# A change to a kernel

A Trainium2 kernel in raw Bass. Each change is traced through the code before it is run; then its result is given, and at the end why.

## The inputs

From the reference program:

~~~python
D_MODEL = 1024
BATCH = 1
SEQ = 256
DEPTH = 1
DEC_BATCH = 1
DEC_SEQ = 64
PAST_LEN = 128
CHUNK = 64
GLA_HEADS = 4
GLA_DK = D_MODEL // 2 // GLA_HEADS
GLA_DV = D_MODEL // GLA_HEADS
GLA_RANK = 16
GLA_GATE_NORM = 16.0
GLA_NORM_EPS = 1e-5
RWKV_HEAD = 64
RWKV_DIM = D_MODEL
RWKV_HEADS = RWKV_DIM // RWKV_HEAD
RWKV_W_RANK = 64
RWKV_A_RANK = 64
RWKV_G_RANK = 128
RWKV_GN_EPS = 64e-5
SSM_INNER = 2 * D_MODEL
SSM_HEADDIM = 64
SSM_HEADS = SSM_INNER // SSM_HEADDIM
SSM_GROUPS = 4
SSM_STATE = 128
SSM_CONV = 4
SSM_CONV_DIM = SSM_INNER + 2 * SSM_GROUPS * SSM_STATE
SSM_NORM_EPS = 1e-5
N_EXPERTS = 64
TOP_K = 8
N_EXPERT_GROUPS = 8
TOPK_GROUPS = 4
D_EXPERT = D_MODEL // 4
D_SHARED = D_EXPERT
ROUTED_SCALE = 2.5
MOE_BLOCK = 256
DN_ALPHA = (2.0 * DEPTH) ** 0.25
DN_BETA = (8.0 * DEPTH) ** -0.25
LN_EPS = 1e-5
N_GATE = 3 * D_MODEL
GLA_PROJ = 2 * GLA_HEADS * GLA_DK + 2 * GLA_HEADS * GLA_DV + GLA_RANK
SSM_PROJ = SSM_INNER + SSM_CONV_DIM + SSM_HEADS
~~~

The reference program's inputs, by name, type and shape:

~~~text
x_prompt: float32 [1, 256, 1024]
x_sample: float32 [1, 64, 1024]
state_gla: float32 [1, 1, 4, 128, 256]
state_rwkv: float32 [1, 1, 16, 64, 64]
state_rwkv_shift: float32 [1, 1, 1, 3328]
state_ssm: float32 [1, 1, 32, 64, 128]
state_ssm_conv: float32 [1, 1, 3, 3072]
ln_in_g: float32 [1024]
ln_in_b: float32 [1024]
w_in: float32 [1, 1024, 14640]
gla_wa2: float32 [1, 16, 512]
gla_ba: float32 [1, 512]
gla_norm_g: float32 [1, 256]
gla_wo: float32 [1, 1024, 1024]
rwkv_mu: float32 [1, 3328]
rwkv_w0: float32 [1, 1024]
rwkv_w2: float32 [1, 64, 1024]
rwkv_a0: float32 [1, 1024]
rwkv_a2: float32 [1, 64, 1024]
rwkv_g2: float32 [1, 128, 1024]
rwkv_k_k: float32 [1, 1024]
rwkv_k_a: float32 [1, 1024]
rwkv_r_k: float32 [1, 16, 64]
rwkv_ln_g: float32 [1, 1024]
rwkv_ln_b: float32 [1, 1024]
rwkv_wo: float32 [1, 1024, 1024]
ssm_conv_w: float32 [1, 4, 3072]
ssm_conv_b: float32 [1, 3072]
ssm_dt_bias: float32 [1, 32]
ssm_a_log: float32 [1, 32]
ssm_d: float32 [1, 32]
ssm_norm_g: float32 [1, 2048]
ssm_wo: float32 [1, 2048, 1024]
w_out: float32 [1, 1024, 1024]
ln1_g: float32 [1, 1024]
ln1_b: float32 [1, 1024]
w_router: float32 [1, 1024, 64]
router_bias: float32 [1, 64]
exp_w1: float32 [1, 64, 1024, 256]
exp_w3: float32 [1, 64, 1024, 256]
exp_w2: float32 [1, 64, 256, 1024]
sh_w1: float32 [1, 1024, 256]
sh_w3: float32 [1, 1024, 256]
sh_w2: float32 [1, 256, 1024]
ln2_g: float32 [1, 1024]
ln2_b: float32 [1, 1024]
~~~

## The kernel

This version passes the check below. Parts that the changes do not touch are left out, as marked.

~~~python
import concourse.bass as bass
from concourse import mybir
from contextlib import ExitStack, contextmanager
FP32 = mybir.dt.float32
I32 = mybir.dt.int32
ALU = mybir.AluOpType
ACT = mybir.ActivationFunctionType
AX = mybir.AxisListType
D = 1024
KT = D // 128
NTOK = 320
TT3 = 3
L = 64
NCH = NTOK // L
NPC = NCH - 1
HIST = 3
# ... lines 17 to 23 left out
NT = 115
# ... lines 25 to 36 left out
V_BA, V_GNG, V_CW, V_CB, V_SNG, V_DSK, V_DTB, V_ALOG, V_TOK8 = 82, 86, 88, 184, 208, 224, 240, 241, 242
NV = 245
C_ID, C_ONE, C_BLK, C_M2, C_ML, C_E, C_RST, C_LH, C_PM, C_SEL, C_TRI, C_IOTA = (
    0, 128, 256, 384, 512, 576, 640, 1152, 1280, 1296, 1328, 1456)
NC = 1456 + NTOK
DECAY = 0.6065306597126334
GLA_SCALE = 128 ** -0.5
# ... lines 44 to 49 stand in the diff
STEP_ORDER = (0, 2, 1, 3)
MERGE_BANKS = ((0, 1, 2, 2), (3, 5, 4, 4))
def hybrid_layer(nc, io):
    ctx = ExitStack()
    with ctx:
        sems = {}
        def sem(name):
            if name not in sems:
                sems[name] = ctx.enter_context(nc.semaphore(name))
            return sems[name]
        ut = nc.dram_tensor("projected", (NT, 128, NCH, CW), FP32, kind="Internal").ap()
        slots = nc.dram_tensor("expert_rows", (SLOTS, D), FP32, kind="Internal").ap()
        PS = ctx.enter_context(nc.psum_tensor("PS", [128, 8, 512], FP32))
        def sb(name, *shape):
            return ctx.enter_context(nc.sbuf_tensor(name, [128, *shape], FP32))
        CON = sb("constants", NC)
        VEC = sb("feature_vectors", NV)
        HISTS = sb("history", NT, 2, HIST)
        H0 = sb("h0", TT3, D)
        H0T = sb("h0T", KT, NTOK)
        REGION = sb("region", 53100 - (NC + NV + NT * 6 + TT3 * D + KT * NTOK))
        ID, ONE, BLK = (CON[:, c:c + 128] for c in (C_ID, C_ONE, C_BLK))
        M2, ML, E = CON[:, C_M2:C_M2 + 128], CON[:, C_ML:C_ML + 64], CON[:, C_E:C_E + 64]
        LH, PM, SEL, TRI = (CON[:, a:a + n] for a, n in ((C_LH, 128), (C_PM, 16), (C_SEL, 32), (C_TRI, 128)))
        at = [0]
# ... lines 75 to 79 left out
        def take(*shape):
            n = size(shape)
            v = REGION[:, at[0]:at[0] + n]
            at[0] += n
            return shaped(v, *shape)
        def shaped(v, *shape):
            names = "abcd"[:len(shape)]
            if len(shape) <= 1:
                return v
            return v.rearrange(f"p ({' '.join(names)}) -> p {' '.join(names)}",
                               **{k: s for k, s in zip(names[1:], shape[1:])})
# ... lines 91 to 94 left out
        def head(ap, h):
            return ap[64 * h:64 * h + 64]
        def half(ap, h):
            return ap[64 * h:64 * h + 64, :, 64 * h:64 * h + 64]
        def bank(b, *shape, n=512):
            return shaped(PS[:, b, 0:n], *shape)
# ... lines 101 to 106 left out
        mixer_base = at[0]
        UR, US = take(26, L + 1), take(26, L)
        LOW, GS = take(L), take(L)
        (WS, AS, CS, GP, G, GI, KK, SQ, K2, KA, TA, BQ, BV, YS) = (take(8, L) for _ in range(14))
        AR = take(8, 2, L)
        BIN, KIN, BTOK, KTOK, TT = (take(8, L) for _ in range(5))
        VS, XS, SAS, SS = (take(8, L) for _ in range(4))
        PSK = take(2, 8, L)
# ... lines 115 to 121 stand in the diff
        UX, UZ, UM = take(24, CW), take(16, L), take(L)
        XC, TMP2, XS_, XD = take(24, L), take(12, L), take(16, L), take(16, L)
        XTBD, XDBD, XEBD = take(16, 128), take(16, 128), take(16, 128)
# ... lines 125 to 130 left out
        at[0] = mixer_base
        UG, UA, WA2 = take(24, L), take(L), take(512)
        T4, AB4, LB4, CS4, EG, EI, EE, QD, KI, KE, SCT, RG4 = (take(4, L) for _ in range(12))
        VT, KET, SG, O8, SQO, RR = take(8, 128), take(4, 128), take(4, 256), take(8, L), take(8, L), take(8, L)
        mixer_end = at[0]
# ... lines 136 to 161 stand in the diff
            x = XC[:, k]
            for i in range(4):
                e.tensor_tensor(tmp if i else x, UX[:, k, i:i + L], vec(V_CW + 24 * i + k.start, n, L), ALU.mult)
                e.drain()
                if i:
# ... lines 167 to 181 stand in the diff
            more = e.value_load(FLAG[0:1, 0:1], min_val=0, max_val=1)
            with e.If(more > 0):
                yield
        LNB = shaped(REGION[:, mixer_base:mixer_base + 2 * D], 2, D)
        BN = shaped(REGION[:, mixer_base + 2 * D:mixer_base + 2 * D + 36], 3, 2, 6)
        MV = shaped(REGION[:, mixer_base + 2 * D + 36:mixer_base + 2 * D + 42], 3, 2)
        RS = REGION[:, mixer_base + 2 * D + 42:mixer_base + 2 * D + 45]
# ... lines 189 to 195 left out
        def _(sp):
# ... lines 197 to 199 left out
                sp.dma_start(LNB[:, k, :], io['lnv'][k:k + 1, :].to_broadcast([128, D])).then_inc(sem("ln_in"), 16)
# ... lines 201 to 228 left out
            def state_out(s):
                sp.wait_ge(sem("rw_state"), NPC + 1 + s)
                sp.dma_start(io['out_rwkv'][s], SS).then_inc(sem("state_out"), 16)
                sp.wait_ge(sem("state_out"), 16 * (s + 1))
# ... lines 233 to 242 stand in the diff
            fill_weights(NPC, range(RING))
            state_out(0)
            sp.dma_start(SS, io['st_rwkv']).then_inc(sem("state_in"), 16)
# ... lines 246 to 249 left out
            def dt_rows(c):
                sp.wait_ge(sem("rows_free"), c + 1)
                sp.dma_start(UM, ut[T_MISC, :, c, HIST:CW]).then_inc(sem("rows_in"), 16)
# ... lines 253 to 306 left out
                sp.dma_start(UA, ut[T_MISC, :, c, HIST:CW]).then_inc(sem("rows_in"), 16)
                sp.wait_ge(sem("gate_silu"), c + NCH)
                sp.dma_start(UG, ut[T_GLA:T_GLA + 24, :, c, HIST:CW].rearrange("t p w -> p t w")).then_inc(sem("rows_in"), 16)
# ... lines 310 to 330 left out
                sp.dma_start(LN1[:, k, :], io['lnv'][2 + k:3 + k, :].to_broadcast([128, D])).then_inc(sem("ln_in"), 16)
# ... lines 332 to 356 left out
            merge_weights(7, (1,))
# ... lines 358 to 397 stand in the diff
                sp.dma_start(io['out_y'][t, 0:w], ACC[0:w, t, :]).then_inc(sem("y_out"), 16)
            sp.wait_ge(sem("y_out"), 16 * TT3)
        @block.tensor
        def _(pe):
            mm, turned = nc.tensor.matmul, nc.tensor.transpose
            def project(m, i):
                n = m * RING + i
                pe.wait_ge(sem(f"weights_in{i}"), (m + 1) * 16)
# ... lines 406 to 412 left out
                pe.wait_ge(sem("h_ready"), t + 1)
# ... lines 414 to 422 left out
            full = dict(start=True, stop=True)
            def heads(out, lhs, rhs, **kw):
                for j in range(8):
                    for h in range(2):
                        last = mm(head(out(j), h), head(lhs(j), h), head(rhs(j), h), **kw)
                return last
            def heads_onto(out, lhs, rhs, first, end):
                for j in range(8):
                    for h in range(2):
                        last = mm(head(out(j), h), head(lhs(j), h), head(rhs(j), h), start=first and j == 0, stop=end,
                                  skip_group_check=True)
# ... lines 434 to 451 left out
            def rwkv(c, ahead):
# ... lines 453 to 472 left out
                for r in range(6):
# ... lines 474 to 482 left out
                    cols = slice(0, 1) if r == 0 else slice(0, 2) if r < 4 else slice(1, 2)
# ... lines 484 to 503 left out
                if c == NPC:
# ... lines 505 to 532 stand in the diff
            for c in range(NPC):
# ... lines 534 to 605 left out
                pe.wait_ge(sem("rows_in"), one * 32 + 16 * NCH)
# ... lines 607 to 676 left out
            def w_out(t):
# ... lines 678 to 682 left out
                last.then_inc(sem("w_out_done"), 1)
            def route(t):
                w = 128 if t < 2 else 64
                pe.wait_ge(sem("h_ready"), TT3 + t + 1)
# ... lines 687 to 689 left out
                pe.wait_ge(sem("h0T_ready"), TT3 + t + 1)
# ... lines 691 to 695 left out
            route(0)
# ... lines 697 to 704 stand in the diff
                for k in range(KT):
                    last = mm(PS[:, 4 + f, 0:NTOK], w13[:, k, f * 128:f * 128 + 128], H0T[:, k, :],
                              start=(k == 0), stop=(k == KT - 1))
            last.then_inc(sem("shared_hid"), 1)
            pe.wait_ge(sem("chosen"), 1)
            for t in range(TT3):
                for u in range(t + 1):
                    last = mm(PS[:, 3, t * NE:t * NE + NE], TRI if u == t else ONE, CHO[:, u, :], start=(u == 0), stop=(u == t))
            for u in range(TT3):
# ... lines 714 to 720 stand in the diff
                for h in range(2):
                    for f in range(2):
                        last = mm(PS[0:w, 4 + 2 * (t % 2) + h, :], SHID[:, f, t * 128:t * 128 + w],
                                  w2[:, f, h * 512:h * 512 + 512], start=(f == 0), stop=(f == 1))
                last.then_inc(sem("shared_out"), 1)
            pe.drain().then_inc(sem("shared_used"), 1)
# ... lines 727 to 753 stand in the diff
                pe.wait_ge(sem("hid_ready"), n + 1)
# ... lines 755 to 796 stand in the diff
                return nc.scalar.activation(out, in_, f, **kw)
            def root(x, asked, n, done):
                act.wait_ge(sem(asked), n)
                a_(x, x, ACT.Sqrt)
                act.drain().then_inc(sem(done), 1)
            for t in range(TT3):
# ... lines 803 to 806 left out
                a_(H0T[:, :, t * 128:t * 128 + w], src[:, :, 0:w], ACT.Copy).then_inc(sem("h0T_ready"), 1)
            act.wait_ge(sem("vectors_in"), 32)
            act.wait_ge(sem("stage_zero"), 1)
            for i in range(RING):
                nc.scalar.sem_inc(sem(f"store_done{i}"), 16)
# ... lines 812 to 959 left out
                act.wait_ge(sem("rows_in"), one * 32 + 16 * NCH)
# ... lines 961 to 1012 left out
            def x_step(n):
                act.wait_ge(sem("x_half"), n + 1)
                a_(XE[:, 0:4], bank(0, 4, 128), ACT.Copy)
                act.drain().then_inc(sem("x_left"), 1)
            def silu_step(n):
                act.wait_ge(sem("hid_done"), n + 1)
# ... lines 1019 to 1024 left out
            def y_step(n, p):
                act.wait_ge(sem("pair_done"), n + 1)
                act.wait_ge(sem("rows_out"), n + 1)
                a_(Y[:, p, 512:D], PS[:, 6, :], ACT.Copy, scale=GA[:, p:p + 1])
                act.drain().then_inc(sem("y_right"), 1)
            def steady(n, p, more=True):
                silu_step(n)
                if more:
                    x_step(n + 1)
# ... lines 1034 to 1053 stand in the diff
                return dve.tensor_tensor(out, a, b, op)
            def ts(out, a, s1, s2, op0, op1=None):
                return dve.tensor_scalar(out, a, s1, s2, op0, op1) if op1 is not None else \
                    dve.tensor_scalar(out, a, s1, s2, op0)
# ... lines 1058 to 1060 left out
            def layer_norm(X, t, g, b, n_ln, BN=BN, MV=MV, RS=RS, w=128, eps=1e-5):
                X, BN, MV, RS, g, b = X[0:w], BN[0:w], MV[0:w], RS[0:w], g[0:w], b[0:w]
                for k in range(2):
                    dve.bn_stats(BN[:, t, k, :], X[:, t, k * 512:k * 512 + 512])
                dve.drain()
                dve.bn_aggr(MV[:, t, :], BN[:, t, :, :].rearrange("p a b -> p (a b)"))
                dve.drain()
                ts(RS[:, t:t + 1], MV[:, t, 1:2], eps, None, add)
                dve.drain()
                dve.reciprocal(RS[:, t:t + 1], RS[:, t:t + 1])
                dve.drain().then_inc(sem("ln_var"), 1)
                dve.wait_ge(sem("ln_rstd"), n_ln)
                ts(X[:, t, :], X[:, t, :], MV[:, t, 0:1], RS[:, t:t + 1], sub, mul)
                dve.drain()
                tt(X[:, t, :], X[:, t, :], g, mul)
                dve.drain()
                tt(X[:, t, :], X[:, t, :], b, add)
                return dve.drain()
            dve.memset(STG, 0.0)
            dve.drain().then_inc(sem("stage_zero"), 1)
            dve.wait_ge(sem("ln_in"), 32)
# ... lines 1082 to 1084 left out
                layer_norm(H0, t, LNB[:, 0, :], LNB[:, 1, :], t + 1).then_inc(sem("h_ready"), 1)
# ... lines 1086 to 1131 left out
            def rwkv(c, late, ahead):
                one = c + 1
# ... lines 1134 to 1140 stand in the diff
                dve.tensor_copy(GLAST, G[:, :, L - 1])
# ... lines 1142 to 1158 left out
                for rd in range(5):
# ... lines 1160 to 1168 left out
                    else:
                        nc.vector.sem_inc(sem("rw_lv"), 1)
# ... lines 1171 to 1175 left out
                        front_sums(c + 1)
# ... lines 1177 to 1206 stand in the diff
            front_sums(0)
# ... lines 1208 to 1226 left out
                dve.wait_ge(sem("rows_in"), c * 16 + 16)
# ... lines 1228 to 1393 left out
            dve.wait_ge(sem("ln_in"), 64)
# ... lines 1395 to 1398 left out
            def h1(t):
                w = 128 if t < 2 else 64
# ... lines 1401 to 1407 stand in the diff
                dve.drain()
                dve.tensor_reduce(CNT, out, AX.X, add)
# ... lines 1410 to 1459 left out
            route(0)
# ... lines 1461 to 1475 stand in the diff
            dve.drain()
            ts(CNT, CNT, float(CAP), None, ALU.is_gt)
# ... lines 1478 to 1480 left out
            for t in range(TT3):
# ... lines 1482 to 1485 left out
                nc.vector.sem_inc(sem("shared_free"), 1)
            nc.vector.sem_inc(sem("y_left"), 1)
            nc.vector.sem_inc(sem("y_right"), 1)
            nc.vector.sem_inc(sem("rows_out"), 2)
            def onehot(m, p, b):
                for t in range(TT3):
                    for i in range(2):
# ... lines 1493 to 1506 stand in the diff
                tt(HID, SIL, PS[:, 2, 256:512], mul)
                dve.drain().then_inc(sem("hid_ready"), 1)
            def y_step(n, p):
                dve.wait_ge(sem("pair_done"), n + 1)
                ts(Y[:, p, 0:512], PS[:, 5, :], GA[:, p:p + 1], None, mul)
                dve.drain().then_inc(sem("y_left"), 1)
# ... lines 1513 to 1545 stand in the diff
            nc.gpsimd.sem_inc(sem("ss_free_pool"), 1)
            nc.gpsimd.sem_inc(sem("rows_free"), 1)
            r, k, v = US[:, 0:8, :], US[:, 8:16, :], US[:, 16:24, :]
            ptt, mul, add, sub = pool.tensor_tensor, ALU.mult, ALU.add, ALU.subtract
# ... lines 1550 to 1607 left out
            def ssm(c, ahead=True, sample=False):
# ... lines 1609 to 1611 left out
                if ahead:
# ... lines 1613 to 1620 left out
                    nc.gpsimd.sem_inc(sem("ss_free_pool"), 1)
            with pool.Fori(0, NPC - 1) as c:
                ssm(c)
            nc.gpsimd.sem_inc(sem("last_rows"), 1)
            ssm(NPC - 1, True, True)
            nc.gpsimd.sem_inc(sem("last_rows"), 1)
# ... lines 1627 to 1629 left out
                pool.memset(x, 0.0)
# ... lines 1631 to 1657 stand in the diff
    return w.reshape(k // 128, 128, n // ncol, ncol).transpose(2, 1, 0, 3)
# ... lines 1659 to 1705 left out
    for at, name in ((V_MU, 'rwkv_mu'), (V_W0, 'rwkv_w0'), (V_A0, 'rwkv_a0'), (V_KK, 'rwkv_k_k'), (V_KA, 'rwkv_k_a'),
                     (V_RK, 'rwkv_r_k'), (V_LNG, 'rwkv_ln_g'), (V_LNB, 'rwkv_ln_b'), (V_BA, 'gla_ba'),
                     (V_GNG, 'gla_norm_g'), (V_CB, 'ssm_conv_b'), (V_SNG, 'ssm_norm_g')):
# ... lines 1709 to 1756 left out
def kernel(**inputs):
# ... lines 1758 to 1763 left out
    io = {k: nc.dram_tensor(k, v.shape, _mybir.dt.from_np(v.dtype), kind="ExternalInput").ap() for k, v in a.items()}
    for n, s in _OUTS:
        io['out_' + n] = nc.dram_tensor('out_' + n, s, _mybir.dt.float32, kind="ExternalOutput").ap()
# ... lines 1767 to 1770 left out
    rw = r['out_rwkv'].reshape(2, 2, 64, 8, 64).transpose(0, 3, 1, 4, 2).reshape(2, 16, 64, 64)
# ... lines 1772 to 1779 left out
~~~

## The check

Each version is built for the chip and then run in the instruction-level simulator with its race detector on. The run must end, and the outputs must be finite and agree with the reference within bounds. A version can fail by a data race, a semaphore race, a deadlock, NaN or inf, wrong values, a read of memory that it has not written, or a refusal by the build. The simulator fills memory that was never written with NaN and refuses most reads of bytes that still belong to an earlier tile. The race detector takes semaphore waits and drains, with what follows from them, as order. Queue order serves between TensorE's matmuls and transposes, except in the row-tile case below; on another engine it does not order a compute instruction's write after an earlier compute instruction's read, whatever the distance. It also counts as data races, when nothing orders them, two engines on one PSUM bank and 32-partition quadrant, reads included; two matmuls from different row tiles of one tiling mode into one bank and quadrant; and two Pool instructions in which different Q7 cores both read or both write the same 16 partitions, the cores being counted from each operand's start partition. A wait on an engine's compute instruction covers its earlier compute instructions. Most reads of SBUF or PSUM bytes last written under another tensor's name are refused, padding included.

## Change 1, to the kernel above

~~~diff
--- before.py
+++ after.py
@@ -44,6 +44,8 @@
 ALPHA = 2.0 ** 0.25
 NE, TOPK, NG, DE = 64, 8, 8, 256
 CAP = 64
+NP = NE // 2
+SENT = NP - 2
 NBLK = NTOK // CAP
 SLOTS = NTOK * TOPK
 MIX_ORDER = (0, 2, 3, 1)
@@ -115,7 +117,7 @@
         SB, SK = take(8, 2, L), take(8, 2, L)
         PTT = take(8, 2, L)
         SHO, GLAST, GSL = take(26), take(8), take(L)
-        GATE, BVL, RN = take(8, L), take(8, L), take(8, L)
+        GATE, BVL, RN, ZERO = take(8, L), take(8, L), take(8, L), take(D)
         assert at[0] <= REGION.shape[1], at[0]
         LORA, G2 = (OT[:, 16:].rearrange("p a b -> p (a b)")[:, k * D:k * D + D] for k in range(2))
         at[0] = mixer_base
@@ -136,26 +138,33 @@
         at[0] = mixer_base
         GT = take(24, NCH, L)
         GTF = GT.rearrange("p t c w -> p t (c w)")
-        EW = shaped(REGION[:, 0:24576], 2, 12288)
-        W13 = [shaped(EW[:, p, 0:8192], 2, 4096) for p in range(2)]
-        W2 = [shaped(EW[:, p, 8192:12288], 2, 2048) for p in range(2)]
+        slot = [[REGION[:, (2 * r + i) * 6144:(2 * r + i) * 6144 + 6144] for i in range(2)] for r in range(3)]
+        W13 = [[v[:, 0:4096] for v in pair] for pair in slot]
+        W2 = [[v[:, 4096:6144] for v in pair] for pair in slot]
+        ROWS = [shaped(REGION[:, (24576 if k < 3 else 0) + k % 3 * 4096:][:, 0:4096], 4, D) for k in range(6)]
+        assert mixer_base + 24 * NTOK <= mixer_end
         at[0] = mixer_end
-        assert mixer_base + 24 * NTOK <= mixer_end and 24576 <= mixer_end
-        WRT, RB, SCO, CHO, PLACE, TIE3 = take(KT, NE), take(NE), take(3, NE), take(3, NE), take(3, NE), take(3, NE)
+        MG, MTMP, WOUT = take(8, NTOK), take(2, NTOK), take(KT, D)
+        assert at[0] <= 36864
+        at[0] = 36864
+        OH, XE, Y, ACC = take(2, 3, 128), take(KT, 128), take(2, D), take(3, D)
+        PLACE, INFO, SIL, GA = take(3, NE), take(3, 2 * NE), take(256), take(2)
+        TKI, BN2, MV2, RS2, NM2 = take(2), take(3, 2, 6), take(3, 2), take(3), take(3)
+        CNT, FLAGW = take(1), take(1)
+        BN1, MV1, RS1 = BN2, MV2, RS2
+        assert at[0] <= REGION.shape[1], at[0]
+        LN1 = Y
+        at[0] = 36864
+        WRT, RB, SCO, CHO, TIE3 = take(KT, NE), take(NE), take(3, NE), take(3, NE), take(3, NE)
         SBI, TIE, TIE2, TRK, GTE, CTOT = (take(NE) for _ in range(6))
-        TOP, GSC, GM, CNT, FLAGW = take(NG, 8), take(8), take(8), take(1), take(1)
-        INFO, OH, XE = take(3, 2 * NE), take(2, 3, 128), take(KT, 128)
-        SIL, HID, HIDT, SHID, GA = take(256), take(256), take(2, 128), take(2, NTOK), take(2)
-        LN1, BN1, MV1, RS1 = take(2, D), take(3, 2, 6), take(3, 2), take(3)
-        late = at[0]
-        MG, MTMP, WOUT = take(8, NTOK), take(2, NTOK), take(KT, D)
-        assert at[0] <= REGION.shape[1], at[0]
-        at[0] = late
-        Y, ACC, LN2, BN2, MV2, RS2 = take(2, D), take(3, D), take(2, D), take(3, 2, 6), take(3, 2), take(3)
-        assert at[0] <= REGION.shape[1], at[0]
+        TOP, GSC, GM = take(NG, 8), take(8), take(8)
+        assert at[0] <= 36864 + 768 + 1024
+        HF = HISTS.rearrange("p a b c -> p (a b c)")
+        HID, HIDT = HF[:, 0:256], shaped(HF[:, 256:512], 2, 128)
+        HT = H0T.rearrange("p a b -> p (a b)")
+        SHID, LN2 = shaped(HT[:, 0:2 * NTOK], 2, NTOK), shaped(HT[:, 0:2 * D], 2, D)
         IDX = ctx.enter_context(nc.sbuf_tensor("row_index", [128, 2], I32))
         FLAG = ctx.enter_context(nc.sbuf_tensor("overflow", [128, 1], I32))
-        ROWS = shaped(REGION[:, 0:24576], TT3, TOPK, D)
         SKIP = 4096
         def convolve(e, k, tmp):
             n = k.stop - k.start
@@ -167,15 +176,19 @@
                     e.tensor_tensor(x, x, tmp, ALU.add)
                     e.drain()
             e.tensor_tensor(x, x, vec(V_CB + k.start, n, L), ALU.add)
-        def sum_rows(e, t, w, cols):
-            rw = ROWS[0:w, t, :, cols]
-            for k in (4, 2, 1):
-                e.tensor_tensor(rw[:, 0:k], rw[:, 0:k], rw[:, k:2 * k], ALU.add)
-                e.drain()
+        def sum_rows(e, k, cols):
+            t, w = k // 2, 128 if k < 4 else 64
+            rw = ROWS[k][0:w, :, cols]
+            e.tensor_tensor(rw[:, 0:2], rw[:, 0:2], rw[:, 2:4], ALU.add)
+            e.drain()
+            e.tensor_tensor(rw[:, 0], rw[:, 0], rw[:, 1], ALU.add)
+            e.drain()
             e.tensor_tensor(ACC[0:w, t, cols], ACC[0:w, t, cols], rw[:, 0], ALU.add)
             return e.drain()
         def mixer_loads(q):
             return (NT + RING - 1 - q) // RING + 8
+        DOWN_IN = ("weights_in3", "gates_in0", "gates_in1")
+        DOWN_BASE = (16 * mixer_loads(3), 192, 192)
         @contextmanager
         def overflow(e):
             e.wait_ge(sem("flag"), 1)
@@ -233,10 +246,15 @@
             def shift_out(s):
                 sp.wait_ge(sem("last_rows"), 1 + s)
                 sp.dma_start(io['out_shift'][s], SHO).then_inc(sem("last_rows_out"), 16)
+            def clear_rows(c):
+                for a in range(5 * c, 5 * c + 5):
+                    sp.dma_start(slots[a * 128:a * 128 + 128, :], ZERO).then_inc(sem("slots_zero"), 16)
             chunk_rows(0)
             for c in range(NPC - 1):
                 chunk_rows(c + 1)
                 fill_weights(c, range(FILL))
+                clear_rows(c)
+            sp.wait_ge(sem("slots_zero"), 16 * (SLOTS // 128))
             shift_out(0)
             chunk_rows(NPC)
             fill_weights(NPC - 1, range(FILL))
@@ -358,40 +376,51 @@
             sp.dma_start(WRT, io['w_router']).then_inc(sem("router_in"), 16)
             sp.dma_start(RB, io['router_bias'].to_broadcast([128, NE])).then_inc(sem("router_in"), 16)
             sp.wait_ge(sem("merged"), 8)
-            sp.dma_start(W13[1][:, 1, :], io['moe_w'][NE, :, 0:4096]).then_inc(sem("shared_in"), 16)
-            sp.dma_start(W2[1][:, 1, :], io['moe_w'][NE, :, 4096:6144]).then_inc(sem("shared_in"), 16)
-            def up_weights(e, p, i):
-                sp.dma_start(W13[p][:, i, :], io['moe_w'][e, :, 0:4096]).then_inc(sem(f"weights_in{p}"), 16)
-            def down_weights(e, p, i):
-                sp.dma_start(W2[p][:, i, :], io['moe_w'][e, :, 4096:6144]).then_inc(sem(f"weights_in{2 + p}"), 16)
-            for e in range(4):
+            sp.dma_start(slot[1][1], io['moe_w'][NE, :, :]).then_inc(sem("shared_in"), 16)
+            def up_weights(e, r, i):
+                sp.dma_start(W13[r][i], io['moe_w'][e, :, 0:4096]).then_inc(sem(f"weights_in{r}"), 16)
+            def down_weights(e, r, i):
+                sp.dma_start(W2[r][i], io['moe_w'][e, :, 4096:6144]).then_inc(sem(DOWN_IN[r]), 16)
+            for e in (0, 1, 2, 4, 5, 3):
+                if e == 4:
+                    sp.wait_ge(sem("w_out_done"), TT3)
                 if e == 3:
-                    sp.wait_ge(sem("w_out_done"), TT3)
-                    for k in range(2):
-                        sp.dma_start(LN2[:, k, :], io['lnv'][4 + k:5 + k, :].to_broadcast([128, D])).then_inc(sem("ln_in"), 16)
                     sp.wait_ge(sem("shared_used"), 1)
                 up_weights(e, e // 2, e % 2)
                 down_weights(e, e // 2, e % 2)
-            with sp.Fori(1, NE // 4) as m:
-                for p in range(2):
-                    sp.wait_ge(sem("hid_done"), m * 2 + (p - 1))
-                    for i in range(2):
-                        up_weights(m * 4 + (2 * p + i), p, i)
-                    sp.wait_ge(sem("pair_done"), m * 2 + (p - 1))
-                    for i in range(2):
-                        down_weights(m * 4 + (2 * p + i), p, i)
-            sp.wait_ge(sem("pair_done"), NE // 2)
+            for k in range(2):
+                sp.dma_start(LN2[:, k, :], io['lnv'][4 + k:5 + k, :].to_broadcast([128, D])).then_inc(sem("ln_in"), 16)
+            for n in range(3, NP):
+                sp.wait_ge(sem("hid_done"), n - 2)
+                for i in range(2):
+                    up_weights(2 * n + i, n % 3, i)
+                sp.wait_ge(sem("pair_done"), n - 2)
+                for i in range(2):
+                    down_weights(2 * n + i, n % 3, i)
+            def rows_in(k):
+                t, w = k // 2, 128 if k < 4 else 64
+                rows = slots[t * 1024:t * 1024 + w * 8, :].rearrange("(p k) d -> p k d", k=8)
+                sp.dma_start(ROWS[k][0:w], rows[:, k % 2 * 4:k % 2 * 4 + 4, :]).then_inc(sem(f"rows_in{k}"), 16)
+            sp.wait_ge(sem("pair_done"), SENT)
+            sp.wait_ge(sem("rows_out"), SENT + 2)
+            for k in range(6):
+                if k == 3:
+                    sp.wait_ge(sem("pair_done"), SENT + 1)
+                rows_in(k)
             with overflow(sp):
-                with sp.Fori(0, NE // 2) as m:
-                    sp.wait_ge(sem("pair_done"), m * (NBLK - 1) + NE // 2)
+                sp.wait_ge(sem("cleared"), 1)
+                for a in range(SLOTS // 128):
+                    sp.dma_start(slots[a * 128:a * 128 + 128, :], ROWS[0][:, 0, :]).then_inc(sem("slots_zero"), 16)
+                sp.wait_ge(sem("slots_zero"), 16 * (SLOTS // 128) * 2)
+                with sp.Fori(0, NP) as m:
+                    sp.wait_ge(sem("pair_done"), m * (NBLK - 1) + NP)
                     for i in range(2):
                         up_weights(m * 2 + i, 0, i)
                         down_weights(m * 2 + i, 0, i)
-            sp.wait_ge(sem("rows_over"), 1)
-            for t in range(TT3):
-                w = 128 if t < 2 else 64
-                sp.dma_start(ROWS[0:w, t, :, :], slots[t * 1024:t * 1024 + w * 8, :].rearrange("(p k) d -> p k d", k=8)
-                             ).then_inc(sem(f"slots_in{t}"), 16)
+                sp.wait_ge(sem("pair_done"), NP * NBLK)
+                sp.wait_ge(sem("rows_out"), NP * NBLK + 2)
+                for k in range(6):
+                    rows_in(k)
             for t in range(TT3):
                 sp.wait_ge(sem("y_ready"), t + 1)
                 w = 128 if t < 2 else 64
@@ -505,28 +534,28 @@
                     pe.wait_ge(sem("state_in"), 16)
                 heads_onto(lambda j: b[5][:, j], lambda j: SK[:, j, 0], lambda j: VS[:, j], True, False)
                 heads_onto(lambda j: b[5][:, j], lambda j: AR[:, j, 0], lambda j: SS[:, j], False, True
-                           ).then_inc(sem("rw_x"), 1)
+                           ).then_inc(sem("rw_solved"), 1)
                 pe.wait_ge(sem("rw_tt"), one)
                 heads_onto(lambda j: b[0][:, j], lambda j: SS[:, j], lambda j: AR[:, j, 1], True, False)
                 heads_onto(lambda j: b[0][:, j], lambda j: VS[:, j], lambda j: SK[:, j, 1], False, False)
-                pe.wait_ge(sem("rw_xs"), one)
-                heads(lambda j: b[4][:, j], lambda j: TT[:, j], lambda j: XS[:, j], **full).then_inc(sem("rw_sa"), 1)
+                pe.wait_ge(sem("rw_copied"), c * 4 + 1)
+                heads(lambda j: b[4][:, j], lambda j: TT[:, j], lambda j: XS[:, j], **full).then_inc(sem("rw_solved"), 1)
                 heads_onto(lambda j: b[2][:, j], lambda j: KTOK[:, j], lambda j: VS[:, j], True, False)
                 fill(6)
-                pe.wait_ge(sem("rw_sas"), one)
+                pe.wait_ge(sem("rw_copied"), c * 4 + 2)
                 heads_onto(lambda j: b[2][:, j], lambda j: BTOK[:, j], lambda j: SAS[:, j], False, True
-                           ).then_inc(sem("rw_st"), 1)
+                           ).then_inc(sem("rw_solved"), 1)
                 heads_onto(lambda j: b[0][:, j], lambda j: SAS[:, j], lambda j: SB[:, j, 1], False, True
-                           ).then_inc(sem("rw_y"), 1)
+                           ).then_inc(sem("rw_solved"), 1)
                 if ahead:
                     front_bonus(c + 1)
                 fill(7)
-                pe.wait_ge(sem("rw_ys"), one)
-                mm(bank(3), BLK, YS.rearrange("p a b -> p (a b)"), **full).then_inc(sem("rw_mean"), 1)
+                pe.wait_ge(sem("rw_copied"), c * 4 + 3)
+                mm(bank(3), BLK, YS.rearrange("p a b -> p (a b)"), **full).then_inc(sem("rw_solved"), 1)
                 if ahead:
                     values(c + 1)
-                pe.wait_ge(sem("rw_ysq"), one)
-                mm(bank(4), BLK, SQ.rearrange("p a b -> p (a b)"), **full).then_inc(sem("rw_var"), 1)
+                pe.wait_ge(sem("rw_copied"), c * 4 + 4)
+                mm(bank(4), BLK, SQ.rearrange("p a b -> p (a b)"), **full).then_inc(sem("rw_solved"), 1)
             for n in range(PRE, N_RW):
                 project(n // RING, n % RING)
             front_lora(0)
@@ -697,8 +726,8 @@
             w_out(2)
             route(1)
             route(2)
-            pe.wait_ge(sem("shared_in"), 32)
-            w13 = shaped(W13[1][:, 1, :], KT, 512)
+            pe.wait_ge(sem("shared_in"), 16)
+            w13 = shaped(W13[1][1], KT, 512)
             for f in (2, 3, 0, 1):
                 if f == 0:
                     pe.wait_ge(sem("scores"), TT3)
@@ -714,7 +743,7 @@
                 last = mm(PS[:, 3, 192:192 + NE], ONE, CHO[:, u, :], start=(u == 0), stop=(u == TT3 - 1))
             last.then_inc(sem("places"), 1)
             pe.wait_ge(sem("shared_act"), 1)
-            w2 = shaped(W2[1][:, 1, :], 2, D)
+            w2 = shaped(W2[1][1], 2, D)
             for t in range(TT3):
                 w = 128 if t < 2 else 64
                 pe.wait_ge(sem("shared_free"), t + 1)
@@ -727,27 +756,43 @@
             pe.wait_ge(sem("shared_free"), TT3 + 2)
             def tiles(i):
                 return slice(64 * i, 64 * i + 64)
-            def gather(n, m, p, h):
+            def gather(n, m, p, h, sent=True, more=False):
                 if h == 0:
                     pe.wait_ge(sem("onehot"), n + 1)
                     pe.wait_ge(sem("x_left"), n + 1)
                 for k in range(4):
-                    for t in range(TT3):
+                    for t in range(2):
                         last = mm(bank(h, 4, 128)[:, k], H0[:, t, (4 * h + k) * 128:(4 * h + k) * 128 + 128], OH[:, p, t, :],
-                                  start=(t == 0), stop=(t == TT3 - 1))
+                                  start=(h == 0 and k == 0 and t == 0), stop=(h == 1), skip_group_check=True)
                 if h == 0:
+                    for k in range(4):
+                        for g in range(2):
+                            last = mm(bank(g, 4, 128)[:, k], head(H0, g)[:, 2, (4 * g + k) * 128:(4 * g + k) * 128 + 128],
+                                      head(OH, g)[:, p, 2, :], start=(g == 1 and k == 0), stop=(g == 0), skip_group_check=True)
                     last.then_inc(sem("x_half"), 1)
                 else:
-                    for t in range(TT3):
-                        last = mm(PS[:, 4, 0:4], OH[:, p, t, :], INFO[:, t, bass.ds(m * 4, 4)], start=(t == 0), stop=(t == TT3 - 1))
+                    if more:
+                        for t in range(TT3):
+                            last = mm(PS[:, 4, 0:4], OH[:, p, t, :], INFO[:, t, bass.ds(m * 4, 4)], start=(t == 0), stop=(t == TT3 - 1))
+                    else:
+                        for i in range(2):
+                            for t in range(TT3):
+                                last = mm(PS[tiles(i), 4, 0:2], OH[:, p, t, tiles(i)], INFO[:, t, 4 * m + 2 * i:4 * m + 2 * i + 2],
+                                          start=(t == 0), stop=(t == TT3 - 1))
+                    if not sent:
+                        for i in range(2):
+                            for t in range(TT3):
+                                w = 128 if t < 2 else 64
+                                last = mm(PS[tiles(i), 4, 2:3], OH[0:w, p, t, tiles(i)], VEC[0:w, V_TOK8 + t:V_TOK8 + t + 1],
+                                          start=(t == 0), stop=(t == TT3 - 1))
                     last.then_inc(sem("x_done"), 1)
-            def hidden(n, p, loads):
+            def hidden(n, r, loads):
                 pe.wait_ge(sem("x_left"), n + 2)
                 pe.wait_ge(sem("x_right"), n + 1)
-                pe.wait_ge(sem(f"weights_in{p}"), loads * 32 + 16 * mixer_loads(p))
+                pe.wait_ge(sem(f"weights_in{r}"), loads * 32 + 16 * mixer_loads(r))
                 for k in range(KT):
                     for i in range(2):
-                        last = mm(PS[tiles(i), 2, :], XE[:, k, tiles(i)], W13[p][:, i, k * 512:k * 512 + 512],
+                        last = mm(PS[tiles(i), 2, :], XE[:, k, tiles(i)], W13[r][i][:, k * 512:k * 512 + 512],
                                   start=(k == 0), stop=(k == KT - 1))
                 last.then_inc(sem("hid_done"), 1)
             def turn(n):
@@ -755,42 +800,67 @@
                 for f in range(2):
                     last = turned(PS[:, 3, f * 128:f * 128 + 128], HID[:, f * 128:f * 128 + 128], ID)
                 last.then_inc(sem("hid_turned"), 1)
-            def down(n, p, loads):
+            def down(n, r, loads):
                 pe.wait_ge(sem("hidt_ready"), n + 1)
-                pe.wait_ge(sem(f"weights_in{2 + p}"), loads * 32 + 16 * mixer_loads(2 + p))
+                pe.wait_ge(sem(DOWN_IN[r]), loads * 32 + DOWN_BASE[r])
                 pe.wait_ge(sem("y_left"), n + 1)
                 pe.wait_ge(sem("y_right"), n + 1)
                 for h in range(2):
                     for f in range(2):
                         for i in range(2):
                             last = mm(PS[tiles(i), 5 + h, :], HIDT[:, f, tiles(i)],
-                                      W2[p][:, i, f * D + h * 512:f * D + h * 512 + 512], start=(f == 0), stop=(f == 1))
+                                      W2[r][i][:, f * D + h * 512:f * D + h * 512 + 512], start=(f == 0), stop=(f == 1))
                 last.then_inc(sem("pair_done"), 1)
+            back = ((0, 1), (4, 7), (2, 3))
+            def combine(t, p, first=False, last=False):
+                w = 128 if t < 2 else 64
+                for h in range(2):
+                    done = mm(PS[0:w, back[t][h], :], OH[:, p].rearrange("p a b -> p (a b)")[:, t * 128:t * 128 + w],
+                              Y[:, p, h * 512:h * 512 + 512], start=first, stop=last)
+                return done
+            def add_rows(k, first=False):
+                t, w = k // 2, 128 if k < 4 else 64
+                pe.wait_ge(sem(f"rows_in{k}"), 16)
+                for h in range(2):
+                    for j in range(4):
+                        mm(PS[0:w, back[t][h], :], ID[0:w, 0:w], ROWS[k][0:w, j, h * 512:h * 512 + 512],
+                           start=(first and j == 0), stop=False)
             for h in range(2):
                 gather(0, 0, 0, h)
-            def steady(m, p):
-                n = m * 2 + p
-                hidden(n, p, m + 1)
-                gather(n + 1, n + 1, 1 - p, 0)
+            for n in range(NP - 1):
+                hidden(n, n % 3, n // 3 + 1)
+                gather(n + 1, n + 1, (n + 1) % 2, 0)
                 turn(n)
-                gather(n + 1, n + 1, 1 - p, 1)
-                down(n, p, m + 1)
-            with pe.Fori(0, NE // 4 - 1) as m:
-                for p in range(2):
-                    steady(m, p)
-            steady(NE // 4 - 1, 0)
-            hidden(NE // 2 - 1, 1, NE // 4)
-            turn(NE // 2 - 1)
-            down(NE // 2 - 1, 1, NE // 4)
+                gather(n + 1, n + 1, (n + 1) % 2, 1, n + 1 < SENT)
+                down(n, n % 3, n // 3 + 1)
+            n = NP - 1
+            hidden(n, n % 3, n // 3 + 1)
+            pe.wait_ge(sem("turned_back"), 2)
+            pe.wait_ge(sem("y_left"), NP)
+            pe.wait_ge(sem("y_right"), NP)
+            for t in range(2):
+                combine(t, 0, True)
+            turn(n)
+            down(n, n % 3, n // 3 + 1)
+            add_rows(0)
+            pe.wait_ge(sem("y_left"), NP + 1)
+            pe.wait_ge(sem("y_right"), NP + 1)
+            combine(0, 1, False, True).then_inc(sem("tokens"), 1)
+            add_rows(2)
+            combine(1, 1, False, True).then_inc(sem("tokens"), 1)
+            combine(2, 0, True)
+            add_rows(4)
+            combine(2, 1, False, True).then_inc(sem("tokens"), 1)
             with overflow(pe):
-                with pe.Fori(0, NE // 2) as m:
+                pe.wait_ge(sem("added"), TT3)
+                with pe.Fori(0, NP) as m:
                     for b in range(NBLK - 1):
-                        n = m * (NBLK - 1) + (NE // 2 + b)
+                        n = m * (NBLK - 1) + (NP + b)
                         for h in range(2):
-                            gather(n, m, b % 2, h)
-                        hidden(n, 0, m + (NE // 4 + 1))
+                            gather(n, m, b % 2, h, True, True)
+                        hidden(n, 0, m + 12)
                         turn(n)
-                        down(n, 0, m + (NE // 4 + 1))
+                        down(n, 0, m + 12)
         @block.scalar
         def _(act):
             def a_(out, in_, f, **kw):
@@ -1034,20 +1104,23 @@
                 turn_step(n)
                 y_step(n, p)
             x_step(0)
-            with act.Fori(0, NE // 4 - 1) as m:
-                for p in range(2):
-                    steady(m * 2 + p, p)
-            steady(NE // 2 - 2, 0)
-            steady(NE // 2 - 1, 1, False)
+            for n in range(NP):
+                steady(n, n % 2, n + 1 < NP)
             with overflow(act):
-                with act.Fori(0, NE // 2) as m:
+                with act.Fori(0, NP) as m:
                     for b in range(NBLK - 1):
-                        n = m * (NBLK - 1) + (NE // 2 + b)
+                        n = m * (NBLK - 1) + (NP + b)
                         x_step(n)
                         steady(n, b % 2, False)
             for t in range(TT3):
                 w = 128 if t < 2 else 64
-                root(RS2[0:w, t:t + 1], "ln_var", 2 * TT3 + t + 1, "ln_rstd")
+                act.wait_ge(sem("ln_var"), 2 * TT3 + t + 1)
+                a_(RS2[0:w, t:t + 1], RS2[0:w, t:t + 1], ACT.Sqrt)
+                act.drain()
+                a_(NM2[0:w, t:t + 1], NM2[0:w, t:t + 1], ACT.Copy, scale=RS2[0:w, t:t + 1])
+                act.drain()
+                a_(ACC[0:w, t, :], ACC[0:w, t, :], ACT.Identity, scale=RS2[0:w, t:t + 1], bias=NM2[0:w, t:t + 1])
+                act.drain().then_inc(sem("ln_rstd"), 1)
         @block.vector
         def _(dve):
             def tt(out, a, b, op):
@@ -1134,7 +1207,7 @@
                 dve.wait_ge(sem("rw_exp"), one)
                 stt(AR[:, :, 0, :], KK, -1.0, GP, mul, mul)
                 tt(AR[:, :, 1, :], r, G, mul)
-                dve.drain().then_inc(sem("rw_ar"), 1)
+                dve.drain()
                 tt(BIN, KA, GI, mul)
                 tt(KIN, K2, GI, mul)
                 dve.drain().then_inc(sem("rw_ops"), 1)
@@ -1177,30 +1250,30 @@
                 dve.wait_ge(sem("rw_inverse"), c * 6 + 6)
                 tt(TT, w[:, :, 1], PTT[:, :, 1, :], add)
                 dve.drain().then_inc(sem("rw_tt"), 1)
-                dve.wait_ge(sem("rw_x"), one)
+                dve.wait_ge(sem("rw_solved"), c * 6 + 1)
                 dve.tensor_copy(XS, b[5])
-                dve.drain().then_inc(sem("rw_xs"), 1)
-                dve.wait_ge(sem("rw_sa"), one)
+                dve.drain().then_inc(sem("rw_copied"), 1)
+                dve.wait_ge(sem("rw_solved"), c * 6 + 2)
                 dve.tensor_copy(SAS, b[4])
-                dve.drain().then_inc(sem("rw_sas"), 1)
+                dve.drain().then_inc(sem("rw_copied"), 1)
                 if ahead:
                     front_keys(c + 1)
-                dve.wait_ge(sem("rw_st"), one)
+                dve.wait_ge(sem("rw_solved"), c * 6 + 3)
                 tt(SS, SS, b[2], add)
                 dve.drain()
                 tt(SS, SS, GLAST.unsqueeze(2).to_broadcast([128, 8, L]), mul)
                 dve.drain().then_inc(sem("rw_state"), 1)
-                dve.wait_ge(sem("rw_y"), one)
+                dve.wait_ge(sem("rw_solved"), c * 6 + 4)
                 dve.tensor_copy(YS, b[0])
                 if ahead:
                     front_bonus(c + 1)
-                dve.drain().then_inc(sem("rw_ys"), 1)
-                dve.wait_ge(sem("rw_mean"), one)
+                dve.drain().then_inc(sem("rw_copied"), 1)
+                dve.wait_ge(sem("rw_solved"), c * 6 + 5)
                 stt(YS, b[3], -1.0 / 64, YS, mul, add)
                 dve.drain()
                 tt(SQ, YS, YS, mul)
-                dve.drain().then_inc(sem("rw_ysq"), 1)
-                dve.wait_ge(sem("rw_var"), one)
+                dve.drain().then_inc(sem("rw_copied"), 1)
+                dve.wait_ge(sem("rw_solved"), c * 6 + 6)
                 ts(TA, b[4], 1.0 / 64, 64e-5, mul, add)
                 dve.drain()
             front_rates(0)
@@ -1401,7 +1474,11 @@
                 dve.wait_ge(sem("w_out_done"), t + 1)
                 stt(H0[0:w, t, :], H0[0:w, t, :], ALPHA, banks(2 * t, 2, D)[0:w], mul, add)
                 dve.drain()
-                layer_norm(H0, t, LN1[:, 0, :], LN1[:, 1, :], TT3 + t + 1, BN1, MV1, RS1).then_inc(sem("h_ready"), 1)
+                layer_norm(H0, t, LN1[:, 0, :], LN1[:, 1, :], TT3 + t + 1, BN1, MV1, RS1)
+                if t == 2:
+                    dve.tensor_copy(H0[64:128, 2, 512:D], H0[0:64, 2, 512:D])
+                    dve.drain()
+                nc.vector.sem_inc(sem("h_ready"), 1)
             def choose(out, x, th, k, n):
                 ts(out, x, th, None, ALU.is_gt)
                 ts(TIE[:, 0:n], x, th, None, ALU.is_equal)
@@ -1461,15 +1538,20 @@
             h1(2)
             route(1)
             route(2)
+            dve.memset(INFO[64:128, 2], 0.0)
             dve.drain().then_inc(sem("chosen"), 1)
             dve.wait_ge(sem("shared_silu"), 1)
             tt(SHID, SHID, PS[:, 6:8, 0:NTOK], mul)
             dve.drain().then_inc(sem("shared_act"), 1)
             nc.vector.sem_inc(sem("shared_free"), 2)
             dve.wait_ge(sem("places"), 1)
-            ts(PLACE, bank(3, 8, NE)[:, 0:3], 1.0, None, mul)
+            ts(PLACE[:, 0:2], bank(3, 8, NE)[:, 0:2], 1.0, None, mul)
+            for g in range(2):
+                ts(head(PLACE, g)[:, 2], PS[0:64, 3, 128:192], 1.0, None, mul)
             dve.tensor_copy(CTOT, PS[:, 3, 192:192 + NE])
-            ts(TIE3, CHO, -1e4, 1e4, mul, add)
+            ts(TIE3[:, 0:2], CHO[:, 0:2], -1e4, 1e4, mul, add)
+            for g in range(2):
+                ts(head(TIE3, g)[:, 2], CHO[0:64, 2], -1e4, 1e4, mul, add)
             dve.drain()
             tt(PLACE, PLACE, TIE3, add)
             dve.tensor_reduce(CNT, CTOT, AX.X, mx)
@@ -1493,14 +1575,22 @@
                         ts(OH[:, p, t, 64 * i:64 * i + 64], CON[:, C_IOTA + CAP * b:C_IOTA + CAP * b + CAP],
                            PLACE[:, t, bass.ds(m * 2 + i, 1)], None, ALU.is_equal)
                 dve.drain().then_inc(sem("onehot"), 1)
-            def x_step(n, p):
+            def x_step(n, p, sent=True, more=False):
                 dve.wait_ge(sem("x_done"), n + 1)
                 dve.wait_ge(sem("rows_out"), n + 1)
                 dve.tensor_copy(XE[:, 4:8], bank(1, 4, 128))
-                for i in range(2):
-                    q = slice(64 * i, 64 * i + 64)
-                    dve.tensor_copy(GA[q, p:p + 1], PS[q, 4, 2 * i:2 * i + 1])
-                    ts(IDX[q, p:p + 1], PS[q, 4, 2 * i + 1:2 * i + 2], float(SKIP), None, add)
+                if more:
+                    for i in range(2):
+                        q = slice(64 * i, 64 * i + 64)
+                        dve.tensor_copy(GA[q, p:p + 1], PS[q, 4, 2 * i:2 * i + 1])
+                        ts(IDX[q, p:p + 1], PS[q, 4, 2 * i + 1:2 * i + 2], float(SKIP), None, add)
+                    dve.drain().then_inc(sem("x_right"), 1)
+                    return
+                dve.tensor_copy(GA[:, p:p + 1], PS[:, 4, 0:1])
+                if sent:
+                    ts(IDX[:, p:p + 1], PS[:, 4, 1:2], float(SKIP), None, add)
+                else:
+                    ts(TKI[:, p:p + 1], PS[:, 4, 2:3], 0.125, None, mul)
                 dve.drain().then_inc(sem("x_right"), 1)
             def hid_step(n):
                 dve.wait_ge(sem("silu_ready"), n + 1)
@@ -1513,33 +1603,64 @@
             onehot(0, 0, 0)
             onehot(1, 1, 0)
             x_step(0, 0)
-            def steady(n, p, more=True):
+            for n in range(NP):
                 hid_step(n)
-                if more:
-                    x_step(n + 1, 1 - p)
-                    onehot(n + 2, p, 0)
-                y_step(n, p)
-            with dve.Fori(0, NE // 4 - 1) as m:
-                for p in range(2):
-                    steady(m * 2 + p, p)
-            hid_step(NE // 2 - 2)
-            x_step(NE // 2 - 1, 1)
-            y_step(NE // 2 - 2, 0)
-            steady(NE // 2 - 1, 1, False)
-            with overflow(dve):
-                with dve.Fori(0, NE // 2) as m:
-                    for b in range(NBLK - 1):
-                        n = m * (NBLK - 1) + (NE // 2 + b)
-                        onehot(m, b % 2, b + 1)
-                        x_step(n, b % 2)
-                        steady(n, b % 2, False)
-            dve.wait_ge(sem("ln_in"), 96)
+                if n + 1 < NP:
+                    x_step(n + 1, (n + 1) % 2, n + 1 < SENT)
+                if n + 2 < NP:
+                    onehot(n + 2, n % 2, 0)
+                if n == NP - 2:
+                    for p in range(2):
+                        ts(OH[:, p].rearrange("p a b -> p (a b)")[:, 0:NTOK], CON[:, C_IOTA:C_IOTA + NTOK], TKI[:, p:p + 1],
+                           None, ALU.is_equal)
+                        dve.drain().then_inc(sem("turned_back"), 1)
+                y_step(n, n % 2)
             for t in range(TT3):
                 w = 128 if t < 2 else 64
-                dve.wait_ge(sem(f"slots_in{t}"), 16)
-                sum_rows(dve, t, w, slice(0, 640))
+                dve.wait_ge(sem(f"rows_in{2 * t + 1}"), 16)
+                sum_rows(dve, 2 * t + 1, slice(0, 640))
+            for t in range(TT3):
+                w = 128 if t < 2 else 64
+                dve.wait_ge(sem("tokens"), t + 1)
                 dve.wait_ge(sem("rows_summed"), t + 1)
-                layer_norm(ACC, t, LN2[:, 0, :], LN2[:, 1, :], 2 * TT3 + t + 1, BN2, MV2, RS2, w).then_inc(sem("y_ready"), 1)
+                b = PS[0:w, 4:8:3, :] if t == 1 else PS[0:w, 2 * (t > 0):2 * (t > 0) + 2, :]
+                acc = ACC[0:w, t, :].rearrange("p (a b) -> p a b", b=512)
+                tt(acc, acc, b, add)
+                dve.drain().then_inc(sem("added"), 1)
+            with overflow(dve):
+                dve.memset(ROWS[0][:, 0, :], 0.0)
+                dve.drain().then_inc(sem("cleared"), 1)
+                with dve.Fori(0, NP) as m:
+                    for b in range(NBLK - 1):
+                        n = m * (NBLK - 1) + (NP + b)
+                        onehot(m, b % 2, b + 1)
+                        x_step(n, b % 2, True, True)
+                        hid_step(n)
+                        y_step(n, b % 2)
+                for k in range(6):
+                    dve.wait_ge(sem(f"rows_in{k}"), 32)
+                    sum_rows(dve, k, slice(0, D))
+            dve.wait_ge(sem("ln_in"), 96)
+            def normed(t, w):
+                dve.wait_ge(sem("ln_rstd"), 2 * TT3 + t + 1)
+                x = ACC[0:w, t, :]
+                tt(x, x, LN2[0:w, 0, :], mul)
+                dve.drain().then_inc(sem("scaled"), 1)
+            for t in range(TT3):
+                w = 128 if t < 2 else 64
+                for k in range(2):
+                    dve.bn_stats(BN2[0:w, t, k, :], ACC[0:w, t, k * 512:k * 512 + 512])
+                dve.drain()
+                dve.bn_aggr(MV2[0:w, t, :], BN2[0:w, t, :, :].rearrange("p a b -> p (a b)"))
+                dve.drain()
+                ts(RS2[0:w, t:t + 1], MV2[0:w, t, 1:2], 1e-5, None, add)
+                ts(NM2[0:w, t:t + 1], MV2[0:w, t, 0:1], -1.0, None, mul)
+                dve.drain()
+                dve.reciprocal(RS2[0:w, t:t + 1], RS2[0:w, t:t + 1])
+                dve.drain().then_inc(sem("ln_var"), 1)
+                if t:
+                    normed(t - 1, 128)
+            normed(2, 64)
         @block.gpsimd
         def _(pool):
             meet(pool, 1)
@@ -1631,27 +1752,33 @@
             pool.drain().then_inc(sem("zeroed"), 1)
             meet(pool, 4)
             last_slot = pool.to_reg(SLOTS - 1)
-            def scatter(m, p):
-                pool.wait_ge(sem("y_left"), m * 2 + (p + 2))
-                pool.wait_ge(sem("y_right"), m * 2 + (p + 2))
+            def scatter(m, p, n):
+                pool.wait_ge(sem("y_left"), n + 2)
+                pool.wait_ge(sem("y_right"), n + 2)
                 nc.gpsimd.sem_inc(sem("rows_taken"), 1)
                 pool.indirect_dma_start(slots[:, :], bass.IndirectOffsetOnAxis(ap=IDX[:, p:p + 1], axis=0),
                                         Y[:, p, :], None, bounds_check=last_slot, oob_is_err=False
                                         ).then_inc(sem(f"rows_sent{p}"), 16)
                 pool.wait_ge(sem(f"rows_sent{p}"), m * 16 + 16)
                 nc.gpsimd.sem_inc(sem("rows_out"), 1)
-            with pool.Fori(0, NE // 4) as m:
-                for p in range(2):
-                    scatter(m, p)
+            pool.wait_ge(sem("slots_zero"), 16 * (SLOTS // 128))
+            for n in range(SENT):
+                scatter(n // 2, n % 2, n)
+            for t in range(TT3):
+                pool.wait_ge(sem(f"rows_in{2 * t + 1}"), 16)
+                sum_rows(pool, 2 * t + 1, slice(640, D)).then_inc(sem("rows_summed"), 1)
             with overflow(pool):
-                with pool.Fori(NE // 4, NE // 4 * NBLK) as m:
+                pool.wait_ge(sem("tokens"), TT3)
+                nc.gpsimd.sem_inc(sem("rows_out"), 2)
+                pool.wait_ge(sem("slots_zero"), 16 * (SLOTS // 128) * 2)
+                with pool.Fori(0, NP // 2 * (NBLK - 1)) as m:
                     for p in range(2):
-                        scatter(m, p)
-            pool.drain().then_inc(sem("rows_over"), 1)
+                        scatter(m + SENT // 2, p, m * 2 + (NP + p))
             for t in range(TT3):
                 w = 128 if t < 2 else 64
-                pool.wait_ge(sem(f"slots_in{t}"), 16)
-                sum_rows(pool, t, w, slice(640, D)).then_inc(sem("rows_summed"), 1)
+                pool.wait_ge(sem("scaled"), t + 1)
+                ptt(ACC[0:w, t, :], ACC[0:w, t, :], LN2[0:w, 1, :], add)
+                pool.drain().then_inc(sem("y_ready"), 1)
 def _tiles(w, ncol):
     import numpy as np
     k, n = w.shape
~~~

### Trace

1. The hunks, in order.
- Constants: NP = 32, SENT = 30.
- RWKV layout: `ZERO` = take(D) after RN.
- Expert layout: three slots of two 6144-word experts, ROWS as six views, MG/MTMP/WOUT moved, small tiles from 36864. LN1 aliases Y, HID/HIDT alias HISTS, and SHID/LN2 alias H0T.
- `sum_rows` works on half-token blocks; DOWN_IN and DOWN_BASE are new.
- SP: `clear_rows`, a wait on `slots_zero`, single shared-weight load, a three-slot ring, row loads and an overflow path.
- PE and DVE RWKV: semaphores merged into `rw_solved` and `rw_copied`.
- PE experts: row-tiled gather, transposed one-hot combine, `add_rows`.
- ACT: unrolled loop, and the last normalisation is applied there.
- DVE: duplicated upper-half token rows, TKI, sums, `added`, `cleared`, `normed`.
- Pool: 30 scatters, half sums, an overflow path, the final bias.

2. Space. REGION holds 53100 - (1776 + 245 + 690 + 3072 + 2560) = 44757 words. The late tiles after 36864 are 768 + 1024 + 2048 + 3072 + 192 + 384 + 256 + 2 + 2 + 36 + 6 + 3 + 3 + 1 + 1 = 7798, ending at 44662. That leaves 95 words, or 380 bytes, so it fits. The router overlay is 1152 + 384 + 80 = 1616, below 1792.

3. MG + MTMP + WOUT = 2560 + 640 + 8192 = 11392, so `assert at[0] <= 36864` needs mixer_end <= 25472. The old assert gives mixer_end >= 24576, and the old late layout allowed 25876. The exact value rests on left-out takes. The GLA block is 2112 + 3072 + 4096 = 9280, so mixer_base lies between 15296 and about 16192 if the assert holds.

4. Where is ZERO? The RWKV takes sum as 3354 + 128 + 7168 + 1024 + 2560 + 2048 + 1024 = 17306, then SB/SK 2048, PTT 1024, SHO/GLAST/GSL 98 and GATE/BVL/RN 1536, giving 22012. ZERO therefore starts at mixer_base + 22012, at least 37308, and ends 1024 words later. The total is at most about 39228, within REGION.

5. Who writes ZERO before its first read? The reader is `sp.dma_start(slots[a * 128:a * 128 + 128, :], ZERO).then_inc(sem("slots_zero"), 16)`, first reached for c = 0 after `chunk_rows(1)`. The name is new, so any writer by that name must be an added line. The added lines that contain ZERO are the take and this DMA. The added memsets are `dve.memset(INFO[64:128, 2], 0.0)` and, inside the overflow path, `dve.memset(ROWS[0][:, 0, :], 0.0)`, at word 24576. Neither touches ZERO.

6. Could older writes cover those bytes? `dve.memset(STG, 0.0)` clears the stage, whose take is not printed. LNB, BN, MV and RS stop at mixer_base + 2093. The printed SSM takes reach mixer_base + 13192. GLA stops at mixer_base + 9280. The `pool.memset(x, 0.0)` stands after the SSM loop on Pool, ahead of "zeroed", and its list is not shown. RWKV's own former end was exactly where ZERO begins. No printed line writes the tail, and no printed wait before `clear_rows` asks for a writer. The DMA therefore takes bytes that nothing printed has initialised, and these carry NaN in the simulator. This is met in the first trip.

7. Does the clearing reach its count? `for c in range(NPC - 1)` with NTOK = 320, L = 64, NCH = 5, NPC = 4 runs c = 0, 1, 2. Each trip issues a = 5c .. 5c+4: 0-4, 5-9, 10-14. That is 15 DMAs and 240 increments. The next line is `sp.wait_ge(sem("slots_zero"), 16 * (SLOTS // 128))`, with SLOTS = 2560, so 320. The only other increments lie in `overflow(sp)`, much later on the same SP queue. SP would stop at 240 of 320. The wait cannot be met on any schedule. It is a second fault, reached later than the first DMA of step 6.

8. RWKV semaphores. PE increments `rw_solved` six times per chunk: x, sa, st, y, mean, var. DVE waits c*6+1 to c*6+6 in that order. `rw_copied` rises four times, at XS, SAS, YS and SQ, against waits c*4+1 to c*4+4. For c = 3 the last waits are 24 and 16, the totals 24 and 16. The dropped `rw_ar` had a waiter only if a left-out line holds one; none is printed.

9. Expert ring. Pair n uses slot n % 3 with loads n//3 + 1. For n = 0, 1, 2 the initial order 0,1,2,4,5,3 fills slots 0, 1, 2, with expert 3 after `shared_used`. For n = 3, SP waits `hid_done` >= 1, then `pair_done` >= 1. The last, n = 31, is slot 1 with 11 loads. Slot 0 also ends at 11 (n = 30), and the overflow asks m + 12, consistent. Slot 2 ends at n = 29; ROWS 0-2 overlie it after `pair_done` >= 30. ROWS 3-5 overlie slot 0 and wait for 31. These orders close.

10. Row-tiled gather. Token block 2 uses `head(H0, g)` and `head(OH, g)` on partitions 0-63 and 64-127, writing bank g. The two row tiles go to different banks, so the Trainium skill's rule on row tiles and one bank is kept within the pair. In bank 0, k = 0 starts the group at t = 0. Bank 1 is started by g = 1, k = 0 before the h = 1 adds. `first_mm` clears bits over the bank, and the remaining columns then overwrite on first touch, as the PSUM page describes.

11. Scatter and combine. Pool sends pairs 0-29, and `rows_out` reaches 2 + 30 = 32. `x_step(31)` on DVE waits `rows_out` >= 32, which is met. DVE derives TKI for 30 and 31 from bank 4 column 2. `y_left` starts at 1 and reaches 33 after pair 31, meeting `NP + 1`. Unsent pairs leave slot rows unwritten, so the cleared rows are essential.

12. Weighing. Two faults sit in the same SP loop. The hang at 240 of 320 is certain from printed lines. The unwritten ZERO is read earlier in program order, on c = 0, before the wait is reached; only an unseen blanket write over the RWKV tail could save it. The forecast is that the run stops first on the read of never-written memory, with the deadlock as the next candidate.

Verdict before the run: it reads memory that it has not written, or goes out of bounds (chance of passing: 2 in 100).

### Result

The version deadlocked.

~~~text
DeadlockException: Deadlock detected!
simulate(): machine quiescent with 8 timeline(s) still parked — deadlock:
  Core 0: SP waits for an instruction of its own.
  The program has branches, so an instruction said to be still to come may never run.
  Core 0: SP is stuck at I-195 (EventSemaphore, just before kernel.py:248): slots_zero (Sem117) is 240 and must be >= 320. SP I-930 (DMACopy, kernel.py:413) would add 16, but comes 337 instructions after this wait, on the same engine; 19 more instructions would add to it.
  Core 0: ACT is stuck at I-7897 (EventSemaphore, just before kernel.py:867): tile_done (Sem110) is 56 and must be >= 57. PE I-2898 (Matmult, kernel.py:437) would add 1, but comes 8 instructions after I-2890, where PE is stuck; 58 more instructions would add to it.
  Core 0: DVE is stuck at I-9532 (TensorTensor, kernel.py:1127): rw_scores (Sem169) is 6 and must be >= 7. PE I-2915 (Matmult, kernel.py:456) would add 1, but comes 24 instructions after I-2890, where PE is stuck; 3 more instructions would add to it.
  Core 0: PL is stuck at I-11438 (TensorTensor, kernel.py:1673): rw_ur_in (Sem116) is 64 and must be >= 80. SP I-198 (DMACopy, kernel.py:238) would add 16, but comes 2 instructions after I-195, where SP is stuck.
  Core 0: PE is stuck at I-2890 (EventSemaphore, just before kernel.py:437): weights_in0 (Sem104) is 224 and must be >= 240. SP I-200 (DMACopy, kernel.py:220) would add 16, but comes 3 instructions after I-195, where SP is stuck; 39 more instructions would add 
~~~

## Trying a fix

Step 7 found this fault: `NPC - 1` is 3, each trip adds 5 * 16 = 80, and the message has SP stuck with `slots_zero` at 240, asking 320. The unwritten `ZERO` of steps 5 and 6 gave no earlier stop, but no printed line writes it, so both need mending.

~~~diff
--- before.py
+++ after.py
@@ -251,8 +251,10 @@
                     sp.dma_start(slots[a * 128:a * 128 + 128, :], ZERO).then_inc(sem("slots_zero"), 16)
             chunk_rows(0)
+            sp.wait_ge(sem("stage_zero"), 1)
             for c in range(NPC - 1):
                 chunk_rows(c + 1)
                 fill_weights(c, range(FILL))
                 clear_rows(c)
+            clear_rows(NPC - 1)
             sp.wait_ge(sem("slots_zero"), 16 * (SLOTS // 128))
             shift_out(0)
@@ -1151,4 +1153,5 @@
                 return dve.drain()
             dve.memset(STG, 0.0)
+            dve.memset(ZERO, 0.0)
             dve.drain().then_inc(sem("stage_zero"), 1)
             dve.wait_ge(sem("ln_in"), 32)
~~~

The fourth call covers blocks 15 to 19, so 20 DMAs reach 320 and every slot row is written. The memset stands before the drain that raises `stage_zero`, and SP waits for it before reading `ZERO`. The main risk is behind the old stop: the expert ring, the semaphore bases of the down weights and the row-tiled gather have never run, and left-out takes decide their overlaps. That keeps the chance moderate. Chance of passing: 62 in 100.

The patched version passed the check.

The run confirms the count: the fourth call issues the last five DMAs, 320 is reached, and all outputs pass. Nothing of the change is given up; the patched version was not run on a chip. It cures the stall. That `ZERO` "need[s] mending" was a guess at left-out lines: the memset and the `stage_zero` wait were tested only together with the count, so neither is shown to be needed, and the order they add may be spare.

## Why change 1 failed

An awaited count must be reachable from increments that do not stand behind the wait, on the same engine or through another engine's wait for something behind it. That follows from the code; the Trainium skill's page on debugging hangs names unsatisfiable semaphore waits as a cause, so a chip would hang too (not run).

Before the change there was no clearing and no such wait: Pool scattered the rows of all 32 pairs, where it now sends 30. The last blocks must be cleared, so lowering the wait would have been no cure.

The trace in hindsight. Step 7 had the cause and the right numbers. Step 6 went wrong where it says that the bytes "carry NaN in the simulator", which the printed lines do not show, and step 12 ranked by it. Step 5 says that "any writer by that name must be an added line", which is true of the name only. `ZERO` is a slice of REGION, so an unchanged write to REGION under another view can cover it. The takes behind `dve.memset(STG, 0.0)` and some SSM tiles are not printed, so the suspicion could not be closed as a fault. The list behind `pool.memset(x, 0.0)` is not the answer: Pool was stuck ahead of that line when all 15 DMAs had completed.

Those DMAs read `ZERO` and no read was refused, which speaks against the stop that step 12 forecast. The patched version writes `ZERO` first, so its pass settles nothing about who wrote it before.

Step 12's own words should have decided: the shortfall was certain from printed lines on every schedule, while the `ZERO` read depended on unseen ones. Step 8 stops one chunk early: `if c == NPC:` in the PE's `rwkv` shows a chunk c = 4, so the last waits and the totals are 30 and 20, not 24 and 16; they still match.

To carry over. When a new DMA loop feeds a semaphore wait, multiply trips by DMAs by 16 and compare with the awaited count, leaving out increments that stand behind that wait, on the same queue or through another engine's wait. Rank such a certain shortfall above an uninitialised read whose possible writer lies in unprinted lines.
